# A change to a kernel

A Trainium2 kernel in raw Bass. Each change is traced through the code before it is run; then its result is given, and at the end why.

## The inputs

From the reference program:

~~~python
D_MODEL = 1024
BATCH = 1
SEQ = 256
DEPTH = 2
MEM_LEN = 256
HEAD_DIM = 64
ROPE_THETA = 10000.0
NORM_EPS = 1e-6
BLOCK = 128
SWA_HEADS = 8
SWA_KV_HEADS = 2
SWA_WINDOW = 128
MLA_HEADS = 8
MLA_Q_RANK = 384
MLA_KV_RANK = 256
MLA_NOPE_DIM = 64
MLA_ROPE_DIM = 32
MLA_V_DIM = 64
A_Q = SWA_HEADS * HEAD_DIM
A_KV = SWA_KV_HEADS * HEAD_DIM
EVEN_IN = A_Q + 2 * A_KV + MLA_Q_RANK + MLA_KV_RANK + MLA_ROPE_DIM
EVEN_SPLITS = [A_Q, A_Q + A_KV, A_Q + 2 * A_KV, A_Q + 2 * A_KV + MLA_Q_RANK,
               A_Q + 2 * A_KV + MLA_Q_RANK + MLA_KV_RANK]
EVEN_OUT = SWA_HEADS * HEAD_DIM + MLA_HEADS * MLA_V_DIM
DIL_HEADS = D_MODEL // HEAD_DIM
DIL_PATTERNS = ((128, 1), (512, 4), (2048, 16))
X_HEADS = 4
X_HEAD_DIM = 128
FFN_HIDDEN = -(-8 * D_MODEL // (3 * 256)) * 256
GRID_W = 64
CTX_LEN = 256
EPS = 1e-6
POOL_WINDOWS = (2, 4, 8, 16)
POOL_GROUPS = 4
POOL_GROUP_DIM = D_MODEL // 16
POOL_WIDTH = POOL_GROUPS * POOL_GROUP_DIM
SGU_CHUNK = 128
SGU_HEADS = 4
NA_KH = 8
def setup_inputs(seed=0):
    out = dict(first_inputs(seed))
    for name, value in second_inputs(seed + 1).items():
        if name != "x":
            out[name + "_2"] = value
    return out
def setup_inputs(seed=0):
    import zlib
    import numpy as np
    out = dict(_drawn_inputs(seed))
    spreads = {}
    factors = {'l0_mix_norm': 8.0,
     'l0_sinks': 7.463,
     'l0_q_norm': 8.0,
     'l0_kv_norm': 8.0,
     'l0_x_norm': 8.0,
     'l0_mem_norm': 8.0,
     'l0_ffn_norm': 6.231,
     'l1_mix_norm': 8.0,
     'l1_x_norm': 8.0,
     'l1_mem_norm': 8.0,
     'l1_ffn_norm': 6.571,
     'ctx_2': 21.48,
     'pool_scale_2': 2.708,
     'na_rpb_2': 7.528,
     'c_ctx_2': 8.0}
    for name, (base, spread) in spreads.items():
        noise = np.random.default_rng([zlib.crc32(name.encode()), seed]).standard_normal(out[name].shape)
        drawn = base * np.exp(spread * noise) if base else spread * noise
        out[name] = jnp.asarray(drawn.astype(out[name].dtype))
    for name, factor in factors.items():
        out[name] = (out[name] * factor).astype(out[name].dtype)
    return out
~~~

## The kernel

This version passes the check below. Parts that the changes do not touch are left out, as marked.

~~~python
from contextlib import ExitStack
import numpy as np
import concourse.bass as bass
from concourse import mybir
F32 = mybir.dt.float32
F32R = mybir.dt.float32r
I32 = mybir.dt.int32
ACT = mybir.ActivationFunctionType
ALU = mybir.AluOpType
AX = mybir.AxisListType
P = 128
D = 1024
KD = D // P
S = 256
NB = S // P
NEG = -1.0e30
EPS = 1e-6
SWA_H, MLA_H, DIL_H, X_H, NA_H = 8, 8, 16, 4, 8
FFN1 = 2816
FFN2 = 4096
BANK = 512
# ... lines 22 to 41 left out
        at = base
# ... lines 43 to 47 left out
def constants():
# ... lines 49 to 54 left out
    rot64 = np.zeros((P, P))
# ... lines 56 to 88 left out
    spread = np.zeros((P, 4, P))
# ... lines 90 to 93 left out
def masks():
# ... lines 95 to 97 left out
    swa = np.where((d >= 0) & (d <= 127), 0.0, NEG)
# ... lines 99 to 113 left out
def build(nc, A, out):
    vcol = vec_columns()
    ctx = ExitStack()
    with ctx:
        def sb(name, shape, dt=F32):
            return ctx.enter_context(nc.sbuf_tensor(name, shape, dt))
        def sem(name):
            return ctx.enter_context(nc.semaphore(name))
        XC = sb("resid", [P, KD, 2 * S])
        AT = sb("normed", [P, 2, KD, 2 * S], F32R)
# ... lines 124 to 127 left out
        WK = sb("work", [P, 6400])
        BIAS = sb("bias", [P, NB, NA_H, S])
        MASK = sb("mask", [P, 3 * BANK])
        CST = sb("cst", [P, NCONST])
        ROPE = sb("rope", [P, 4, S])
        SM = sb("scores", [P, 4, BANK])
        RSTD = sb("rstd", [P, 2 * S])
        PT = sb("probs_t", [P, 2, 2, BANK])
        VEC = sb("vec", [P, 256])
# ... lines 137 to 139 left out
        SINK = sb("sink", [P, 2, SWA_H])
        STAT = sb("stat", [P, 6, 8])
        EPSC = sb("eps", [P, 1])
# ... lines 143 to 145 left out
        PST = ctx.enter_context(nc.psum_tensor("pst", [P, BANK], F32))
# ... lines 147 to 151 left out
        SKEW = nc.dram_tensor("skew", [2, 120, 64, 127], F32, kind="Internal").ap()
        def const(name, rows=P):
            lo, hi = CONST_COLS[name]
            return CST[0:rows, lo:hi]
        ident, ones = const("ident"), const("ones")
        def view(t, base, shape, p0=0, p1=P):
            n = 1
            for x in t.shape[1:]:
                n *= x
            dims, step = [], 1
            for k in reversed(shape):
                dims.insert(0, [step, k])
                step *= k
            assert base + step <= n
            return bass.AP(tensor=t[:].tensor, offset=p0 * n + base, ap=[[n, p1 - p0]] + dims)
        TMP = view(PT, 2 * BANK, (2, BANK))
        def wk(base, *shape, **kw):
            return view(WK, base, shape, **kw)
# ... lines 170 to 182 left out
        def merged(T):
            n = 2048 // T
            a = hr(2048, n, T)
            return Pair(Rows(a.high, AT[:, 0], n), Rows(a.low, AT[:, 1], n))
        def hr(base, tiles, T):
            return Pair(view(HR, base, (tiles, T)), view(HR, 4096 + base, (tiles, T)))
        at_pair = Pair(AT[:, 0], AT[:, 1])
        nat = [wk(2048 * i, NB, D) for i in range(3)]
        raw_vec = wk(6144, 2, P)
        memt = view(BIAS, 2048, (KD, S))
        memn = view(BIAS, 0, (KD, S))
        q_t = lambda tiles, T: wk(0, tiles, T)
        k_t = lambda tiles, T: wk(2048, tiles, T)
        swa_k = wk(1024, 2, S)
        va = wk(1536, NB, P)
        kr = wk(1792, 1, S, p0=64, p1=96)
        kr_turned = wk(3328, 1, S, p0=64, p1=96)
        cq = wk(2048, 3, S)
        ckv = wk(2816, 2, S)
        sq_cq, sq_ckv = wk(3328, 3, S), wk(4096, 2, S)
        mv = wk(2048, NB, 512)
        mq = wk(4352, MLA_H, S)
        mk = view(BIAS, 2048, (MLA_H, S))
        v_dil = wk(4096, NB, D)
        v_x = wk(3072, NB, 512)
        v_na = wk(4096, 2 * NB, 512)
        sq1 = wk(4352, KD, S)
        sq_x = view(BIAS, 0, (KD, S))
        sq2 = wk(0, KD, 2 * S)
        sq_ctx, sq_row = wk(0, KD, S), wk(1024, KD, S)
        sq_last = view(SM, 0, (KD, S))
        sq_half = (wk(0, KD, S), sq_last)
        pn = wk(0, 4, S)
        u_t = lambda T: wk(1024, 2, T)
        vs = wk(2048, 4, S)
        pool_a = wk(3072, NB, 4, S)
        po = wk(5120, 2, 2 * S)
        y_t = lambda T: wk(0, KD, T)
        out_nat, out_gain = wk(0, NB, D), wk(2048, D)
        OUT_T = ((PSS[0], PSO), (PSS[1], PST))
        lines = wk(0, 2, 127, p1=120)
# ... lines 224 to 228 left out
        cqn, ckvn = hr(2048, 3, S), hr(2816, 2, S)
# ... lines 230 to 236 left out
        def part(src, base, n, at=0):
# ... lines 238 to 250 left out
        MODS = 8
# ... lines 252 to 347 left out
        pieces, raw_at, landed, after, arrivals = {}, {}, {}, {}, []
# ... lines 349 to 382 left out
        causal, swa, dil = (MASK[:, BANK * i:BANK * (i + 1)] for i in range(3))
        swa_tasks = [two_blocks(halves(q_t(4, S), h, 0, S), swa_k[64 * (h % 2):64 * (h % 2) + 64, h // 4, :],
                                swa, [va[:, b, 64 * (h // 4):64 * (h // 4) + 64] for b in range(NB)],
                                ot.tiles(h // 2, h // 2 + 1), 64, h, sink=h, past=True) for h in range(SWA_H)]
        mla_tasks = [two_blocks(mq[0:96, h, :], mk[0:96, h, :], causal,
# ... lines 388 to 412 left out
        def lots_before(tasks):
            return [sum(t["dst"] is not None for t in tasks[:i]) for i in range(len(tasks) + 1)]
        out_banks, turn_banks = {}, {}
        def out_bank(first, lot):
            return out_banks[first][lot % len(out_banks[first])]
        def prob_slots(tasks):
            wide = [MASK[:, 0:BANK], MASK[:, BANK:2 * BANK]] if tasks[0]["nq"] == 1 else []
            return [SM[:, i, :] for i in range(4)] + wide
        first_in = sem("first_in")
# ... lines 422 to 428 stand in the diff
        w_free = sem("w_free")
        rows_copied = sem("rows_copied")
        cols_full = sem("cols_full")
        cols_free = sem("cols_free")
        acc_full = sem("acc_full")
        acc_free = [sem(f"acc_free{i}") for i in range(4)]
        rope_done = sem("rope_done")
        bias_done = sem("bias_done")
        phase = sem("phase")
        chain = {e: sem("chain_" + e) for e in ("act", "dve", "pool")}
        sq_done = sem("sq_done")
# ... lines 440 to 442 left out
        val_done = sem("val_done")
# ... lines 444 to 479 left out
        def arrive(eng):
            eng.drain().then_inc(phase, 1)
# ... lines 482 to 493 left out
        sin64, cos64, sin_mla, cos_mla = (table(lambda i: ROPE[:, i, :], i) for i in range(4))
        sin_axial, cos_axial = table(const, "sin_axial"), table(const, "cos_axial")
        swa_raw = [q_t(4, S)[:, 2 * i:2 * i + 2, :] for i in range(2)] + [swa_k]
# ... lines 497 to 499 left out
        def chunks(dst, nt, T):
            per = BANK // T
            return [dst.tiles(k, min(k + per, nt)) for k in range(0, nt, per)]
# ... lines 503 to 517 left out
        def _(pe):
# ... lines 519 to 524 left out
            def take(kt, n, base=0):
                s = st["split"]
                assert order[st["unit"]][0]
                st["unit"] += 1
                st["split"] += 1
                pe.wait_ge(w_low, split_pieces[s])
                return view(WH, SLOT * (s % NSPLIT), (SLOT,)), view(WL, SLOT * (s % NSPLIT), (SLOT,))
            def grid(w, kt, n, base=0):
                return [x[:, base:base + kt * n].rearrange("p (k n) -> p k n", k=kt) for x in w]
            def used():
                split_free[st["split"] - 1] = (acc_full, st["acc"])
            def bank():
                g = st["acc"]
                st["acc"] += 1
                if g >= 4:
                    pe.wait_ge(acc_free[g % 4], g // 4)
                return PSACC[g % 4]
            def need(n):
                if n > waited[0]:
                    pe.wait_ge(stored, n)
                    waited[0] = n
            def product(dst, triples):
                n = len(triples)
                for i, ((lh, ll), (rh, rl)) in enumerate(triples):
                    mm(dst, lh, rh, start=i == 0, stop=False)
                    mm(dst, lh, rl, start=False, stop=False)
                    ins = mm(dst, ll, rh, start=False, stop=i == n - 1)
                return ins
            def arriving(groups, ready):
                kt = len(groups[0][0][1])
                for k in range(kt):
                    need(ready(k))
                    for outs in groups:
# ... lines 558 to 562 left out
                        if k == kt - 1:
                            ins.then_inc(acc_full, 1)
# ... lines 565 to 567 left out
            def side_by_side(n, src, kt=KD, ready=None):
                for i in range(n):
                    wh, wl = grid(take(kt, 2 * P), kt, 2 * P)
                    tiles = ([bank(), bank()],) if ready is not None and i == 0 else ([None], [None])
                    for n_group, group in enumerate(tiles):
                        if group[0] is None:
                            group[0] = bank()
                        for k in range(kt):
                            if ready is not None and i == 0:
                                need(ready(k))
                            high = src.high[:, k, 0:S]
                            two = both(high, src.low[:, k, 0:S])
                            for j, b in enumerate(group):
# ... lines 581 to 586 left out
                                else:
                                    mm(b[:, 0:S], wl[:, k, c], high, start=False, stop=False)
                                    ins = mm(out, wh[:, k, c], two, start=False, stop=k == kt - 1)
                                    if k == kt - 1:
                                        ins.then_inc(acc_full, 1)
                    used()
            def groups_of(groups, ready):
                if ready is None:
                    for g in groups:
                        for dst, triples in g(bank()):
                            ins = product(dst, triples)
                        ins.then_inc(acc_full, 1)
                else:
                    arriving([g(bank()) for g in groups], ready)
            def turned(w, cols, src, kt, T, M=P, ready=None):
                wh, wl = w
                def group(m):
                    return lambda b: [
                        (b[0:M, T * j:T * j + T],
                         [((wh[:, k, cols[i]:cols[i] + M], wl[:, k, cols[i]:cols[i] + M]),
                           (src.high[:, k, 0:T], src.low[:, k, 0:T])) for k in range(kt)])
                        for j, i in enumerate(m)]
                groups_of([group(m) for m in banks(len(cols), T)], ready)
# ... lines 610 to 618 left out
            def project(n, src, T=S, ready=None, m=2, kt=KD):
                for i in range(n):
                    turned(grid(take(kt, m * P), kt, m * P), [P * j for j in range(m)], src, kt, T,
                           ready=ready if i == 0 else None)
                    used()
# ... lines 624 to 662 left out
            def mean_square(sq, nt, T):
# ... lines 664 to 670 left out
                ins.then_inc(acc_full, 1)
            def spread(T, at=0, dst=PST, to=None, column=False):
                w, sel = T // 4, const("spread")
                to = at if to is None else to
                st["spread"] += 1
                pe.wait_ge(root_done, st["spread"])
                for j in range(4):
                    ins = mm(dst[:, to + w * j:to + w * j + w], sel[:, P * j:P * j + P], RSTD[:, at:at + w],
                             start=True, stop=True)
                if column:
                    for j in range(4):
                        lo = w * (j % 2)
                        ins = mm(dst[lo:lo + w, T + j // 2:T + j // 2 + 1], RSTD[:, at:at + w], sel[:, P * j:P * j + 1],
                                 start=True, stop=True)
                ins.then_inc(spread_done, 1)
            def copied(g):
                pe.wait_ge(acc_free[g % 4], g // 4 + 1)
            def rotate(raw, rot, name, g):
                copied(g)
                for r in raw:
                    rotated.setdefault(name, []).append(st["acc"])
                    st["rope"] += 1
                    b = bank()
                    p0, n = r.start_partition(), r.shape[0]
                    for j in range(r.shape[1]):
                        ins = mm(b[p0:p0 + n, S * j:S * j + S], rot[p0:p0 + n, p0:p0 + n], r[:, j, :],
                                 start=True, stop=True)
                    ins.then_inc(acc_full, 1)
            def attention(tasks, mods=0, lead=None, tail=None, keys=None, ropes=None, late=None):
# ... lines 700 to 748 left out
                for j in range(pairs + 2):
                    if 0 < j <= pairs:
                        turn(2 * j - 2)
                    if j + 1 < pairs:
# ... lines 753 to 755 left out
                        if j + 1 == late:
                            pe.wait_ge(rope_done, st["rope"])
# ... lines 758 to 776 left out
            def heads_product(stores):
# ... lines 778 to 788 left out
                def rest():
                    part(3, KD).then_inc(acc_full, 1)
# ... lines 791 to 813 left out
            def last_product(src, step):
# ... lines 815 to 832 left out
                ins.then_inc(acc_full, 1)
# ... lines 834 to 840 left out
            def turn_in(src):
                for j in range(4):
# ... lines 843 to 847 left out
                    ins.then_inc(acc_full, 1)
# ... lines 849 to 854 left out
            nc.tensor.transpose(b[:, 128:244], raw_vec[0:116, 1, :], ident[0:116, 0:116]).then_inc(acc_full, 1)
# ... lines 856 to 859 left out
            for l in range(2):
                ready = one_by_one() if l else by_tile(S)
                st["store"] += 4
                if l == 0:
                    project(1, at_pair, ready=ready)
                    pe.wait_ge(mem_in, 16)
                    turn_in(nat[1])
                    project(1, at_pair)
                    mean_square(sq_x, KD, S)
                    project(1, at_pair)
                    spread(S, at=S)
                    pe.wait_ge(ctx_in, 16)
                    turn_in(nat[2])
                    wh, wl = w = grid(take(8, 160), 8, 160)
                    b = bank()
                    for t in range(NB):
                        c = slice(P * t, P * t + P)
                        product(b[:, c], [((AT[:, 0, k, c], AT[:, 1, k, c]), (wh[:, k, 0:P], wl[:, k, 0:P]))
                                          for k in range(KD)])
                    product(b[0:96, S:2 * S], [((wh[:, k, 64:160], wl[:, k, 64:160]),
                                                (AT[:, 0, k, 0:S], AT[:, 1, k, 0:S])) for k in range(KD)])\
                        .then_inc(acc_full, 1)
# ... lines 882 to 903 stand in the diff
                            c = slice(P * t, P * t + P)
                            b = bank()
                            product(b[:].rearrange("p (h d) -> p h d", h=8),
# ... lines 907 to 913 stand in the diff
                        out.append(st["acc"])
                        if i < 8:
                            project(1, at_pair, ready=ready if i == 0 else None)
                        else:
                            values(1)
                        if i == 0:
                            mean_square(sq1, KD, S)
                        elif i == 1:
                            spread(S, column=True)
                        else:
                            rotate(dil_raw[i - 2:i - 1], const("rot64"), "dil", out[i - 2])
                    values(1)
                    attention(dil_tasks, MODS, lead=lambda: values(1), tail=heads_product)
                pe.wait_ge(cols_free, st["pair"])
                side_by_side(3, ot)
                project(1, at_pair.tokens(S, 2 * S))
# ... lines 930 to 953 left out
                        st["store"] += tiles // 2
# ... lines 955 to 965 left out
            for l in range(2):
                T = 2 * S if l == 0 else S
                blocks = list(range(T // P))
                if l == 0:
# ... lines 970 to 981 left out
                    ins.then_inc(acc_full, 1)
# ... lines 983 to 994 left out
                ins.then_inc(acc_full, 1)
# ... lines 996 to 1003 left out
                for s in range(T // S):
# ... lines 1005 to 1010 left out
                    ins.then_inc(acc_full, 1)
                if l:
                    spread(S, at=S)
                for s in range(T // S):
# ... lines 1015 to 1019 left out
                    ins.then_inc(acc_full, 1)
                pe.wait_ge(ln_done, 4 if l == 0 else 6)
                for s in range(T // S):
# ... lines 1023 to 1031 left out
                    ins.then_inc(acc_full, 1)
# ... lines 1033 to 1047 left out
                attention(na_tasks(l), 0 if l else MODS, lead=lambda: values(1, blocks=[0, 1, 2, 3]), tail=gate_tail,
                          keys=st["acc"] - 3, ropes=st["rope"] - 1)
# ... lines 1050 to 1091 left out
                        st["store"] += tiles * T // BANK
# ... lines 1093 to 1116 left out
        def _(pool):
# ... lines 1118 to 1121 left out
            def skew():
# ... lines 1123 to 1129 left out
                for i in range(16):
                    pool.wait_ge(w_low, split_pieces[ffn_split[0] + 2 * i - 1])
                    l, j = i // 8, i % 8
                    src = bass.AP(tensor=WK[:].tensor, offset=127 * l, ap=[[6400, 120], [0, 8], [1, 127]])
                    pool.dma_start(SKEW[l][:, 8 * j:8 * j + 8, :], src).then_inc(skew_w, 16)
            def rope(raw, cosv, name):
                for g, r in zip(rotated[name], raw):
                    pool.wait_ge(acc_full, g + 1)
                    nc.gpsimd.tensor_tensor(r, r, cosv(r), ALU.mult).then_inc(rot_done, 1)
                    st["rot"] += 1
                    pool.wait_ge(rot_done, st["rot"])
            def attention(tasks, lead=None):
                slots, first = prob_slots(tasks), st["task"]
                for n, t in enumerate(tasks):
                    if n == 2 and lead is not None:
                        lead()
                    pool.wait_ge(inv_done, first + n + 1)
                    p = slots[n % len(slots)][:, 0:t["first"]]
                    nc.gpsimd.tensor_scalar(p, p, STAT[:, n % len(slots), 6:7], None, ALU.mult).then_inc(p_done, 1)
                st["task"] += len(tasks)
            def bias(l):
                if l == 0:
                    pool.wait_ge(skew_w, 16 * 18)
                for r in range(4):
                    for i in range(4):
                        src = bass.AP(tensor=SKEW.tensor, offset=(l * 120 + i + 7 - r) * 64 * 127 + 63,
                                      ap=[[126, 64], [15 * 64 * 127, NA_H], [1, 64]])
                        dst = BIAS[64 * (r % 2):64 * (r % 2) + 64, r // 2, :, 64 * i:64 * i + 64]
                        pool.dma_start(dst, src).then_inc(bias_in, 16)
                pool.wait_ge(bias_in, 16 * 16 * (l + 1))
                win = const("window")
                for i in range(NB * NA_H):
# ... lines 1162 to 1167 stand in the diff
            skew()
            rope(dil_raw, cos64, "dil")
            attention(dil_tasks)
            st["task"] += X_H
            pool.wait_ge(o_full, st["task"])
            for l in range(2):
                if l:
                    pool.wait_ge(max_done, st["task"])
                nc.gpsimd.memset(wpool, 0.0).then_inc(pad_zero, 1)
                bias(l)
                rope(na_raw(2 * S if l == 0 else S), cos_axial, f"na{l}")
                attention(na_tasks(l))
        @block.scalar
        def _(act):
            st = {"phase": 0, "chain": 0, "acc": 0, "task": 0, "sig": 0, "split": 0, "store": 0, "res": [], "lot": 0,
                  "pair": 0, "roots": 0}
            go = lambda: fence(act, st)
            for done, src, dst in (
# ... lines 1186 to 1190 left out
                act.dma_start(dst, src).then_inc(done, 16)
            def bank():
                g = st["acc"]
                st["acc"] += 1
                act.wait_ge(acc_full, g + 1)
                return PSACC[g % 4], acc_free[g % 4]
            def split(n=1):
                for _ in range(n):
                    s = st["split"]
                    if s >= len(split_ids):
                        return
                    st["split"] += 1
                    u = split_ids[s]
                    if s >= NSPLIT:
                        act.wait_ge(*split_free[s - NSPLIT])
                    for n, (w0, nw, _) in enumerate(pieces[u]):
                        act.wait_ge(w_full[landed[u, n][0]], landed[u, n][1])
                        r = raw_at[u, n]
                        nc.scalar.activation(WH[:, s % NSPLIT, w0:w0 + nw], RAW[:, r:r + nw], ACT.Copy)\
                            .then_inc(w_high, 1)
            def copy_out(dst, src=lambda b: b[:, 0:BANK], scale=1.0):
                b, free = bank()
                nc.scalar.activation(dst, src(b), ACT.Copy, scale=scale).then_inc(free, 1)
# ... lines 1214 to 1216 left out
            def squares(src, sq, nt, T, res=False):
                nc.scalar.activation(SCRATCH[:, st["roots"] % 11:st["roots"] % 11 + 1], EPSC[:], ACT.Sqrt)
                st["roots"] += 1
                for k in range(nt):
                    if res:
                        g = st["res"][k * len(st["res"]) // nt]
                        act.wait_ge(acc_free[g % 4], g // 4 + 1)
                    nc.scalar.activation(sq[:, k, 0:T], src[:, k, 0:T], ACT.Square).then_inc(sq_done, 1)
            def residual_squares(units, sq, T, gain=None):
# ... lines 1226 to 1228 left out
                for u in range(units):
                    if u < units - 1:
                        split()
                    for i in range(n * u // units, n * (u + 1) // units):
                        g = st["acc"] + i
                        act.wait_ge(acc_free[g % 4], g // 4 + 1)
                        for k in range(KD * i // n, KD * (i + 1) // n):
                            nc.scalar.activation(sq[:, k, 0:T], XC[:, k, 0:T], ACT.Square,
                                                 scale=1.0 if gain is None else gain[:, k:k + 1]).then_inc(sq_done, 1)
# ... lines 1238 to 1242 left out
            def gained_highs(units, gain, n=4):
                nc.scalar.activation(SCRATCH[:, st["roots"] % 11:st["roots"] % 11 + 1], EPSC[:], ACT.Sqrt)
                st["roots"] += 1
                for u in range(units):
                    if u < units - 1:
                        split()
                    for i in range(n * u // units, n * (u + 1) // units):
# ... lines 1250 to 1252 left out
                        for k in tiles:
                            st["store"] += 1
                            nc.scalar.activation(at_pair.high[:, k, 0:S], XC[:, k, 0:S], ACT.Copy,
                                                 scale=VEC[:, gain + k:gain + k + 1]).then_inc(high_done, 1)
# ... lines 1257 to 1259 left out
            def root(nt, T, at=0, bias=EPSC):
                b, free = bank()
                w = T // 4
                nc.scalar.activation(RSTD[:, at:at + w], b[:, 0:w], ACT.Sqrt, scale=1.0 / (nt * P),
                                     bias=bias[:]).then_inc(free, 1)
            def tmp_like(i, d):
                return view(PT, BANK * (2 + i % 2), tuple(d.shape[1:]))
            def highs(dsts, ready=None):
                for d in dsts:
                    i = st["store"]
                    st["store"] += 1
                    if ready is None:
                        st["val"] = st.get("val", 0) + 1
                        act.wait_ge(val_done, st["val"])
                    else:
                        act.wait_ge(*ready)
                    nc.scalar.activation(d.high, tmp_like(i, d.high), ACT.Copy).then_inc(high_done, 1)
            def shifted_highs(l, which, T, dsts=None, s0=0, k=0):
                for d in norm_chunks(T) if dsts is None else dsts:
# ... lines 1279 to 1281 left out
                    act.wait_ge(val_done, st["val"])
# ... lines 1283 to 1290 left out
            def shape(n):
                return lambda b: b[:, 0:BANK].rearrange("p (a n) -> p a n", a=n)
            shape2 = shape(2)
            def attention(tasks, mods=0, lead=None):
# ... lines 1295 to 1339 left out
            def merged_high(T, k):
                st["store"] += 1
                st["val"] += 1
                act.wait_ge(val_done, st["val"])
                nc.scalar.activation(merged(T).high[:, k, 0:T], y_t(T)[:, k, :], ACT.Copy).then_inc(high_done, 1)
# ... lines 1345 to 1358 left out
            nc.scalar.activation(VEC[:, 128:244], b[:, 128:244], ACT.Copy).then_inc(free, 1)
# ... lines 1360 to 1364 left out
            for l in range(2):
                if l == 0:
# ... lines 1367 to 1370 left out
                    copy_out(swa_raw[1], shape2, 64 ** -0.5)
                    split()
                    root(KD, S, at=S)
                    f = vcol["final_norm"]
                    nc.scalar.activation(ROOTED, VEC[:, f:f + KD], ACT.Square).then_inc(gain_done, 1)
                    nc.scalar.activation(EPS2, EPSC[:], ACT.Square).then_inc(gain_done, 1)
                    act.wait_ge(gain_done, 2)
                    nc.scalar.activation(ROOTED, ROOTED, ACT.Sqrt, bias=EPSC[:]).then_inc(gain_done, 1)
                    copy_out(swa_raw[2], shape2)
                    split()
                    turned_in(XC[:, :, S:2 * S])
                    highs(mem_chunks()[0:2])
                    b, free = bank()
                    nc.scalar.activation(va, b[:, 0:S].rearrange("p (a n) -> p a n", a=2), ACT.Copy)
                    nc.scalar.activation(kr[:, 0, :], b[64:96, S:2 * S], ACT.Copy).then_inc(free, 1)
                    split()
                    highs(mem_chunks()[2:4])
# ... lines 1388 to 1411 stand in the diff
                    def mla_lead():
                        for i in range(4):
                            copy_out(mk[0:64, 2 * i:2 * i + 2, :], lambda b: shape2(b)[0:64])
                        st["acc"] += 5
                        for i in range(NB):
                            copy_out(mv[:, i, :])
                        split()
                    attention(swa_tasks + mla_tasks, MODS, lead=mla_lead)
                else:
# ... lines 1421 to 1423 left out
                    root(KD, S)
                    split(3)
                    for i in range(4):
                        highs(mem_chunks()[i:i + 1])
# ... lines 1428 to 1662 left out
        def _(dve):
# ... lines 1664 to 1667 left out
            pending = []
            BIG = 3.0e38
            def link(ins):
                st["chain"] += 1
                ins.then_inc(chain["dve"], 1)
                dve.wait_ge(chain["dve"], st["chain"])
            def bank():
                g = st["acc"]
                st["acc"] += 1
                dve.wait_ge(acc_full, g + 1)
                return PSACC[g % 4], acc_free[g % 4]
            def own(free):
                dve.wait_ge(free, (st["acc"] - 1) // 4 + 1)
            def split(n=1):
                for _ in range(n):
                    s = st["split"]
                    if s >= len(split_ids):
                        return
                    st["split"] += 1
                    u = split_ids[s]
                    done = split_pieces[s] - len(pieces[u])
                    for n, (w0, nw, _) in enumerate(pieces[u]):
                        dve.wait_ge(w_high, done + n + 1)
                        r, c = raw_at[u, n], slice(w0, w0 + nw)
                        V.tensor_tensor(WL[:, s % NSPLIT, c], RAW[:, r:r + nw], WH[:, s % NSPLIT, c].bitcast(F32),
                                        ALU.subtract).then_inc(w_low, 1)
                        raw_free[u, n] = (w_low, done + n + 1)
            def tmp_like(i, d):
                return view(PT, BANK * (2 + i % 2), tuple(d.shape[1:]))
            def low():
                i, d, shifts = pending.pop(0)
                dve.wait_ge(high_done, i + 1)
                t, high = tmp_like(i, d.low), d.high.bitcast(F32)
# ... lines 1701 to 1707 left out
            def room():
                while len(pending) > 1:
                    low()
                i = st["store"]
                st["store"] += 1
                if i >= 2:
                    dve.wait_ge(stored, i - 1)
                return i
            def flush():
                while pending:
                    low()
# ... lines 1719 to 1724 left out
            def spreaded():
                st["spread"] += 1
                dve.wait_ge(spread_done, st["spread"])
            def rstd(T, at=0):
                inverted(T, at)
                spreaded()
            def norm(src, dsts, T, gain, at=0, halfway=None, lead=None):
                rstd(T, at)
                k = 0
                for n, d in enumerate(dsts):
                    if lead is not None and n == 2:
                        lead()
                    if halfway is not None and 2 * n == len(dsts) + 1:
                        flush()
                        halfway()
                    i = room()
                    t = tmp_like(i, d.high)
                    for j in range(d.high.shape[1]):
                        ins = V.scalar_tensor_tensor(t[:, j, :], src[:, k, 0:T], VEC[:, gain + k:gain + k + 1],
                                                     PST[:, at:at + T], ALU.mult, ALU.mult)
                        k += 1
# ... lines 1746 to 1751 stand in the diff
                    if gain is None:
                        ins = V.tensor_tensor(dst[:, k, :], src[:, k, 0:S], PST[:, at:at + S], ALU.mult)
                    else:
                        ins = V.scalar_tensor_tensor(dst[:, k, :], src[:, k, 0:S], VEC[:, gain + k:gain + k + 1],
                                                     PST[:, at:at + S], ALU.mult, ALU.mult)
                link(ins)
            def mod_gain(l, which):
                gcol = vcol[f"norm{which + 1}_g_2"] + 8 * l
                m = 48 * l + 24 * which + 8
                for s in range(2):
                    link(V.scalar_tensor_tensor(MGAIN[:, which, :, s], MODC[:, m:m + 8, s], 1.0,
                                                VEC[:, gcol:gcol + 8], ALU.add, ALU.mult))
            def mod_tiles(l, which, dsts, T, s0=0, k=0, hold=False):
                for d in dsts:
                    i = room()
                    t = tmp_like(i, d.high)
                    parts = [(k + j, j, s) for j in range(d.high.shape[1]) for s in range(T // S)]
# ... lines 1769 to 1772 left out
                    ins.then_inc(val_done, 1)
# ... lines 1774 to 1793 left out
            def times_row(dst, g, scale=1.0):
                dve.wait_ge(acc_full, g + 1)
                V.scalar_tensor_tensor(dst, PSACC[g % 4][:].rearrange("p (a n) -> p a n", a=2), scale, RROW2, ALU.mult,
                                       ALU.mult).then_inc(acc_free[g % 4], 1)
            def memory(l, lo=0, hi=4):
                gain = vcol[f"l{l}_mem_norm"]
                for n, d in list(enumerate(mem_chunks()))[lo:hi]:
# ... lines 1801 to 1805 left out
                    ins.then_inc(val_done, 1)
# ... lines 1807 to 1827 left out
            def turned(ins):
                st["turned"] += 1
                ins.then_inc(rope_done, 1)
                dve.wait_ge(rope_done, st["turned"])
            def key_turned():
                b, free = bank()
                V.tensor_tensor(kr_turned[:, 0, :], b[64:96, 0:S], sin_mla(kr)[:, 0, :], ALU.mult).then_inc(free, 1)
# ... lines 1835 to 1840 left out
            def rope(raw, sinv):
                dve.wait_ge(stored, st["store"])
                for i, r in enumerate(raw):
                    b, free = bank()
                    p0, n = r.start_partition(), r.shape[0]
                    m = r.shape[1]
                    rot = b[p0:p0 + n, 0:S * m].rearrange("p (a n) -> p a n", a=m)
                    tmp = TMP[p0:p0 + n, 0, 0:S * m].rearrange("p (a n) -> p a n", a=m)
                    V.tensor_tensor(tmp, rot, sinv(r), ALU.mult).then_inc(free, 1)
                    st["rot"] += 1
                    dve.wait_ge(rot_done, st["rot"])
                    own(free)
                    turned(V.tensor_tensor(r, r, tmp, ALU.add))
            def final_tiles(u):
# ... lines 1855 to 1857 left out
                for t in (1, 0):
# ... lines 1859 to 1861 left out
                    V.tensor_tensor(out_nat[:, t, c], OUT_T[t][u // 2][:, S * (u % 2):S * (u % 2) + S], out_gain[:, c],
                                    ALU.mult).then_inc(fin_y, 1)
# ... lines 1864 to 1899 left out
            def attention(tasks, mods=0, lead=None, both=False, between=()):
# ... lines 1901 to 1908 left out
                def maxima(j):
# ... lines 1910 to 1913 left out
                    if tasks[a]["nq"] == 1:
                        for n in (a, a + 1):
                            st["chain"] += 1
                            fold(n, 0, BIG, 2).then_inc(chain["dve"], 1)
                        for n in (a, a + 1):
                            dve.wait_ge(chain["dve"], st["chain"] - a - 1 + n)
                            fold(n, 1, STAT[:, n % len(slots), 2:3], 0).then_inc(max_done, 1)
                    else:
                        for n in (a, a + 1):
                            h = tasks[n]["sink"]
                            low = BIG if h is None else SINK[:, 1, h:h + 1]
                            fold(n, 0, low, 0)
                            fold(n, 1, low, 1).then_inc(max_done, 1)
                def inverse(n):
# ... lines 1928 to 1935 left out
                    if both:
                        p = slots[n % len(slots)][:, 0:S]
                        V.tensor_scalar(p, p, stat[:, 6:7], None, ALU.mult).then_inc(p_done, 1)
                    p, c = slots[n % len(slots)][:, S:2 * S], 5 + t["nq"]
                    V.tensor_scalar(p, p, stat[:, c:c + 1], None, ALU.mult).then_inc(p_done_dve, 1)
                def output(n):
                    d = tasks[n]["dst"]
                    if d is not None:
                        dve.wait_ge(high_done, st["store"] + 1)
                        st["store"] += 1
                        V.tensor_tensor(d.low[:, 0, :], out_bank(first, lots[n])[:, 0:S],
                                        d.high[:, 0, :].bitcast(F32), ALU.subtract).then_inc(stored, 1)
# ... lines 1948 to 1976 left out
            def angle(i):
                if i == 0:
                    dve.wait_ge(const_in, 32)
                    link(V.tensor_copy(posf, SM[:, 2, 0:S].bitcast(I32)))
                f = const("freq64" if i < 2 else "freq_mla")
                ang = ROPE[:, i, :]
                quarter = 0.25 if i % 2 else 0.0
                link(V.tensor_scalar(ang, posf, f, None, ALU.mult))
                link(V.tensor_scalar(turns, ang, float(1 / (2 * np.pi)), quarter, ALU.mult, ALU.add))
                link(V.tensor_scalar(turns, turns, MAGIC, None, ALU.add))
                link(V.tensor_scalar(turns, turns, MAGIC, None, ALU.subtract))
                for c in (C1, C2, C3):
                    link(V.scalar_tensor_tensor(ang, turns, -c, ang, ALU.mult, ALU.add))
                if i % 2:
                    link(V.tensor_scalar(ang, ang, float(np.pi / 2), None, ALU.add))
                link(V.tensor_scalar(ang, ang, 3.1415925, -3.1415925, ALU.min, ALU.max))
                if i == 3:
                    V.tensor_copy(STAT[:, 0, 0:1], ROPE[:, 0, 0:1]).then_inc(angles, 1)
            st["acc"] += 1
            for k in range(KD):
                g = st["acc"] + k // 2
                dve.wait_ge(acc_free[g % 4], g // 4 + 1)
                V.tensor_tensor(sq_x[:, k, :], XC[:, k, 0:S], XC[:, k, 0:S], ALU.mult).then_inc(sq_done, 1)
            st["acc"] += 4
            for l in range(2):
                if l == 0:
                    norm(XC, norm_chunks(S), S, vcol["l0_mix_norm"], lead=split)
                    split()
                    angle(0)
                    split()
                    angle(1)
                    split()
                    st["acc"] += 6
# ... lines 2010 to 2028 stand in the diff
                              between=(key_turned, key_spread))
                    st["acc"] += 2
                else:
                    g = st["acc"]
                    st["acc"] += 1
                    split()
                    inverted(S)
                    split()
                    rooted_row(column=True)
# ... lines 2038 to 2062 left out
                gain = vcol[f"l{l}_ffn_norm"]
# ... lines 2064 to 2071 left out
                for kind, c in ffn_turns:
                    tiles = FFN_CHUNKS[c][1]
                    if kind == "in":
                        for m in range(0, tiles, 2):
# ... lines 2076 to 2090 left out
                            V.tensor_tensor(TMP[:, i % 2, :].rearrange("p (a n) -> p a n", a=2), gate,
                                            b[:].rearrange("p (a n) -> p a n", a=2), ALU.mult).then_inc(free, 1)
# ... lines 2093 to 2122 left out
            for l in range(2):
# ... lines 2124 to 2142 left out
                for b in range(nb):
                    V.tensor_scalar(vs[:, b, :], vs[:, b, :], BN[:, b, 6:7], BN[:, b, 8:9], ALU.subtract,
                                    ALU.mult).then_inc(ln_done, 1)
# ... lines 2146 to 2159 left out
                for s in range(T // S):
# ... lines 2161 to 2164 left out
                    V.tensor_scalar(t[:, 1, :], b[:, S:2 * S], VEC[:, ps + 1:ps + 2], None, ALU.mult).then_inc(free, 1)
# ... lines 2166 to 2169 left out
                for s in range(T // S):
# ... lines 2171 to 2173 left out
                    V.tensor_tensor(TMP[:, i % 2, :].rearrange("p (a n) -> p a n", a=2),
                                    b[:, 0:BANK].rearrange("p (a n) -> p a n", a=2),
                                    u_t(T)[:, :, c], ALU.mult).then_inc(free, 1)
# ... lines 2177 to 2190 left out
                for b3 in range(3):
                    for m in range(KD):
# ... lines 2193 to 2204 left out
                        V.tensor_tensor(tmp if b3 else y, SM[:, i % 2, 0:T], b[:, 0:T], ALU.mult).then_inc(free, 1)
                        if b3:
                            own(free)
                            ins = V.tensor_tensor(y, y, tmp, ALU.add)
                            if b3 == 2:
                                ins.then_inc(val_done, 1)
# ... lines 2211 to 2229 left out
                for kind, c in ffn2_turns(T):
# ... lines 2231 to 2233 left out
                    if kind == "in":
                        for m in range(0, tiles, 2):
# ... lines 2236 to 2238 left out
                            if l:
# ... lines 2240 to 2249 left out
                                V.scalar_tensor_tensor(TMP[:, i % 2, :], s, 0.0, s, ALU.max, ALU.mult)\
                                    .then_inc(val_done, 1)
# ... lines 2252 to 2308 left out
            for j in range(2):
# ... lines 2310 to 2312 left out
                V.tensor_scalar(y, y, RCOL[:, 0:1], None, ALU.mult).then_inc(fin_half, 1)
            assert st["split"] == len(split_ids)
        @block.sync
        def _(sp):
# ... lines 2317 to 2328 left out
            for at, i in enumerate(landing):
# ... lines 2330 to 2338 left out
                for n, (_, words, parts) in enumerate(pieces[i]):
# ... lines 2340 to 2346 left out
                    for width, col, src in parts:
                        piece = RAW[:, r:r + words].rearrange("p (k n) -> p k n", n=width)
                        sp.dma_start(piece[:, :, col:col + src.shape[2]], src).then_inc(full, 16)
# ... lines 2350 to 2378 left out
~~~

## The check

Each version is built for the chip and then run in the instruction-level simulator with its race detector on. The run must end, and the outputs must be finite and agree with the reference within bounds. A version can fail by a data race, a semaphore race, a deadlock, NaN or inf, wrong values, a read of memory that it has not written, or a refusal by the build. The simulator fills memory that was never written with NaN and refuses most reads of bytes that still belong to an earlier tile.

## Change 1, to the kernel above

~~~diff
--- before.py
+++ after.py
@@ -422,7 +422,7 @@
         const_in = sem("const_in")
         x_in, mem_in, ctx_in = sem("x_in"), sem("mem_in"), sem("ctx_in")
         masks_in = sem("masks_in")
-        angles = sem("angles")
+        angles, sin_done = sem("angles"), sem("sin_done")
         w_full = [sem(f"w_full{i}") for i in range(NFULL)]
         w_high = sem("w_high_done")
         w_low = sem("w_low_done")
@@ -882,22 +882,33 @@
                     used()
                     project(1, at_pair)
                     project(1, at_pair, m=1)
-                    project(1, at_pair)
                     mean_square(sq_cq, 3, S)
+                    w, b = grid(take(KD, 256), KD, 256), bank()
+                    for m in range(2):
+                        c = slice(P * m, P * m + P)
+                        ins = product(b[:, S * m:S * m + S],
+                                      [((w[0][:, k, c], w[1][:, k, c]),
+                                        (at_pair.high[:, k, 0:S], at_pair.low[:, k, 0:S])) for k in range(KD)])
+                        if m == 0:
+                            spread(S)
+                    ins.then_inc(acc_full, 1)
+                    used()
+                    pe.wait_ge(const_in, 32)
+                    rotate(swa_raw, const("rot64"), "swa", st["acc"] - 3)
+                    st["store"] += 2
+                    need(st["store"])
+                    w = grid(take(3, 576), 3, 576)
+                    turned(w, [96 * h for h in range(4)], cqn, 3, S, M=96)
                     mean_square(sq_ckv, 2, S)
-                    spread(S)
-                    pe.wait_ge(const_in, 32)
-                    rotate(swa_raw, const("rot64"), "swa", st["acc"] - 1)
+                    turned(w, [96 * h for h in range(4, 6)], cqn, 3, S, M=96)
+                    used()
                     spread(S, at=S)
-                    st["store"] += 3
-                    need(st["store"])
-                    turned(grid(take(3, 576), 3, 576), [96 * h for h in range(6)], cqn, 3, S, M=96)
-                    used()
                     turned(grid(take(3, 192), 3, 192), [0, 96], cqn, 3, S, M=96)
                     used()
                     heads = lambda x, k: x[:, k, :].rearrange("p (h d) -> p h d", h=8)[:, :, 64:128]
                     def mla_lead():
                         wh, wl = w = grid(take(2, 1024), 2, 1024)
+                        need(st["store"])
                         turned(w, [P * h for h in range(8)], ckvn, 2, S)
                         rotate(mla_raw, const("rot_mla"), "mla", st["acc"] - 5)
                         for t in range(NB):
@@ -907,7 +918,9 @@
                                     [((ckvn.high[:, k, c], ckvn.low[:, k, c]), (heads(wh, k), heads(wl, k)))
                                      for k in range(2)]).then_inc(acc_full, 1)
                         used()
-                    attention(swa_tasks + mla_tasks, MODS, lead=mla_lead, tail=heads_product, late=SWA_H // 2)
+                    st["store"] += 1
+                    attention(swa_tasks + mla_tasks, MODS, lead=mla_lead, tail=heads_product, late=SWA_H // 2,
+                              keys=st["acc"] - 3)
                 else:
                     out = []
                     for i in range(10):
@@ -1162,6 +1175,7 @@
                     pool.wait_ge(w_low, split_pieces[bias_split[l] + i])
                     row = BIAS[:, i // NA_H, i % NA_H, :]
                     nc.gpsimd.tensor_tensor(row, row, win, ALU.add).then_inc(bias_done, 1)
+            pool.wait_ge(sin_done, 1)
             rope(swa_raw, cos64, "swa")
             attention(swa_tasks + mla_tasks, lead=lambda: rope(mla_raw, cos_mla, "mla"))
             st["task"] += X_H
@@ -1388,24 +1402,24 @@
                     copy_out(cq[:, 0:2, :], shape2)
                     split()
                     copy_out(cq[:, 2, :], lambda b: b[:, 0:S])
-                    split()
-                    copy_out(ckv, shape2)
-                    split()
+                    squares(cq, sq_cq, 3, S)
+                    root(3, S)
                     c = vcol["c_2"]
                     nc.scalar.activation(SILC[:, :, 0:2].rearrange("p k s -> p s k"),
                                          VEC[:, c:c + 16].rearrange("p (s k) -> p s k", s=2), ACT.Silu)
                     act.wait_ge(angles, 1)
-                    nc.scalar.activation(ROPE[:], ROPE[:], ACT.Sin)
-                    act.drain().then_inc(chain["act"], 1)
-                    act.wait_ge(chain["act"], 1)
-                    squares(cq, sq_cq, 3, S)
+                    nc.scalar.activation(ROPE[:], ROPE[:], ACT.Sin).then_inc(sin_done, 1)
+                    split()
+                    highs(chunks(cqn, 3, S))
+                    copy_out(ckv, shape2)
                     squares(ckv, sq_ckv, 2, S)
-                    root(3, S)
+                    split()
+                    st["acc"] += 3
+                    for i in range(2):
+                        copy_out(mq[0:96, 2 * i:2 * i + 2, :], lambda b: shape2(b)[0:96], 96 ** -0.5)
                     root(2, S, at=S)
-                    st["acc"] += 3
-                    highs(chunks(cqn, 3, S) + chunks(ckvn, 2, S))
-                    for i in range(3):
-                        copy_out(mq[0:96, 2 * i:2 * i + 2, :], lambda b: shape2(b)[0:96], 96 ** -0.5)
+                    copy_out(mq[0:96, 4:6, :], lambda b: shape2(b)[0:96], 96 ** -0.5)
+                    highs(chunks(ckvn, 2, S))
                     split()
                     copy_out(mq[0:96, 6:8, :], lambda b: shape2(b)[0:96], 96 ** -0.5)
                     split()
@@ -1746,6 +1760,17 @@
                     ins.then_inc(val_done, 1)
                     pending.append((i, d, None))
                 flush()
+            def gain_tiles(src, dsts, T, gain, at=0):
+                k = 0
+                for d in dsts:
+                    i = room()
+                    t = tmp_like(i, d.high)
+                    for j in range(d.high.shape[1]):
+                        ins = V.scalar_tensor_tensor(t[:, j, :], src[:, k, 0:T], VEC[:, gain + k:gain + k + 1],
+                                                     PST[:, at:at + T], ALU.mult, ALU.mult)
+                        k += 1
+                    ins.then_inc(val_done, 1)
+                    pending.append((i, d, None))
             def plain_norm(src, dst, gain=None, at=0):
                 rstd(S, at)
                 for k in range(KD):
@@ -2010,19 +2035,28 @@
                     plain_norm(memt, memn, at=S)
                     split()
                     memory(0, 0, 2)
+                    angle(2)
+                    angle(3)
                     split()
                     memory(0, 2, 4)
-                    angle(2)
-                    split()
-                    angle(3)
-                    split(2)
-                    st["acc"] += 9
+                    split()
                     dve.wait_ge(masks_in, 32)
                     V.tensor_scalar(SINK[:, 1, :], SINK[:, 0, :], -1.0, None, ALU.mult)
-                    norm(cq, chunks(cqn, 3, S), S, vcol["l0_q_norm"])
-                    norm(ckv, chunks(ckvn, 2, S), S, vcol["l0_kv_norm"], at=S)
-                    rope(swa_raw, sin64)
                     st["acc"] += 8
+                    rstd(S)
+                    gain_tiles(cq, chunks(cqn, 3, S), S, vcol["l0_q_norm"])
+                    split()
+                    flush()
+                    st["acc"] += 1
+                    dve.wait_ge(sin_done, 1)
+                    rope(swa_raw[0:1], sin64)
+                    split()
+                    rope(swa_raw[1:3], sin64)
+                    st["acc"] += 2
+                    rstd(S, S)
+                    gain_tiles(ckv, chunks(ckvn, 2, S), S, vcol["l0_kv_norm"], at=S)
+                    flush()
+                    st["acc"] += 2 + 4
                     split()
                     attention(swa_tasks + mla_tasks, MODS,
                               lead=lambda: rope(mla_raw[0:4], sin_mla),
~~~

### Trace

1. Hunks in the diff's order.
 - Semaphore `sin_done` is added.
 - PE, layer 0: `mean_square(sq_cq)` moves ahead of the ckv product. `spread(S)` sits between that product's two halves. Then come the swa rotation (3 banks), four cqn columns, `mean_square(sq_ckv)`, two more columns, `spread(S, at=S)` and the last two columns. The `need` for ckvn moves into `mla_lead`, and attention gets `keys=`.
 - Pool: waits for `sin_done` before the swa rope.
 - ACT: `squares`, `root`, `copy_out(ckv)`, `highs` and the mq copies are reordered. The drain after Sin goes.
 - DVE: new `gain_tiles`; the norms are split around the swa ropes; the `st["acc"]` skips change.

2. Bank numbering on PE. Call the cq[0:2] bank g. The new sequence is: cq[0:2] g, cq[2] g+1, cq mean square g+2, ckv g+3, rotations g+4 to g+6, columns 0-3 g+7 and g+8, ckv mean square g+9, columns 4-5 g+10, columns 6-7 g+11. The `mla_lead` banks start at g+12.

3. ACT against that list: copies take g and g+1, `root(3, S)` g+2, `copy_out(ckv)` g+3. `st["acc"] += 3` passes g+4 to g+6. Two mq copies take g+7 and g+8, `root(2, S, at=S)` g+9, mq 4:6 g+10, mq 6:8 g+11. Every number agrees.

4. DVE against that list. Before g it passes swa_k (1), `turn_in` (4) and va/kr (1). `st["acc"] += 8` therefore ends at g+2. A further `+= 1` and then `rope` must start at g+4. Does this disagree? The `inverted` body is left out, but the earlier skip of 9 followed by two norms had to reach g+5+... in the old order: 6 + cq, cq, ckv = 9, then two mean squares, then rotation. So `inverted` consumes one bank number. With that, 8 + 1 + 1 = 10, which is g+4. After the ropes, g+7 plus 2 is g+9, `rstd` takes it, and 2 + 4 passes g+10, g+11 and the four mk banks, ending at g+16. PE's MLA rotation starts at g+12+4 = g+16. The counts agree.

5. Rotation wait. `rotate(swa_raw, ..., st["acc"] - 3)` runs with `st["acc"]` at g+4, so `copied(g+1)` waits for the cq[2] copy. ACT is strict FIFO according to the Trainium skill's TensorE page, and all swa copies precede that copy. The slot's next use is g+5, issued later by the same PE queue, so the count cannot be met by another increment. `const_in` is still waited on. Closed.

6. Does `spread(S)` inside the ckv product block? It waits for `root_done`, fed by DVE after ACT's `root(3, S)` at g+2. That root precedes `copy_out(ckv)` on ACT, and `mean_square(sq_cq)` has already raised `acc_full` to g+3. PE later needs the g+3 bank free at g+7; ACT's `highs(chunks(cqn, 3, S))` needs only DVE's `val_done`, which needs `spread_done`. No circle shows. The product accumulates in its own bank while spread writes PST, a different tensor.

7. PST reuse. DVE reads PST[:, 0:256] in `gain_tiles(cq...)`. The second spread writes PST[:, 256:512] in the same bank. It waits for the root released by `rstd(S, S)`, which DVE issues after the cq tiles and their `flush()`. That keeps PE out of the bank.

8. Sin table. ACT's Sin increments `sin_done`; DVE and Pool each wait for 1 before their ropes, and `angles` still guards Sin after `angle(3)`. The later ropes come after those waits on each queue. The removed drain loses no reader.

9. Store counts. cqn has 3 tiles at 2 per chunk, so 2 stores; ckvn has 1. PE adds 2 before its cqn columns, then 1 before attention, and `mla_lead` calls `need(st["store"])` before reading ckvn. ACT's `highs` calls make 2 and 1. `rope` waits `stored` before using TMP, and `gain_tiles` uses `room()`. These close. Splits: ACT drops two and adds two; DVE drops three (one, then `split(2)`) and adds three.

10. WORK columns, since the mq copies now precede the ckv mean square. `sq_cq, sq_ckv = wk(3328, 3, S), wk(4096, 2, S)` gives sq_ckv columns 4096 to 4607: tile 0 is 4096-4351 and tile 1 is 4352-4607. `mq = wk(4352, MLA_H, S)` starts at 4352, with heads 0 and 1 at 4352-4863. So head 0 of mq is exactly tile 1 of sq_ckv, on partitions 0 to 95.

11. Is the overlap live? ACT runs `squares(ckv, sq_ckv, 2, S)`, then `copy_out(mq[0:96, 0:2, :], ...)`, which waits only for `acc_full` >= g+8, raised when PE finishes columns 0-1. PE then still has columns 2-3 in g+8, and only afterwards `mean_square(sq_ckv, 2, S)` in g+9, which reads 4352-4607.

12. Could any wait separate them? ACT's copy would have to wait until g+9 is full, but its wait is for g+8. In the other direction PE's `bank()` for g+9 waits for slot g+5, freed by DVE's rope, not for an mq copy. `mean_square`'s own wait lines are left out; whatever they hold on `sq_done`, it cannot make ACT hold back its earlier write. Even a PE wait that put the read after the write would feed it query values instead of squares. In the old order `root(2, S, at=S)` preceded every mq copy on ACT, and it required the mean square to be full; that protection is gone for the first two copies.

13. Weighing. Bank counts, splits, Sin ordering and PST all close. The ACT write of mq head 0 and the PE read of sq_ckv tile 1 touch the same bytes with nothing ordering them. Corrupted ckv scaling would also give wrong values, but the detector meets the unordered pair first. The forecast is a data race in SBUF.

Verdict before the run: it fails with a data race (chance of passing: 4 in 100).

### Result

The version failed with a data race.

~~~text
RaceCondition: Single-core race (core 0)
READ(work) without proper synchronization with prior op WRITE(work) which is Activation instruction #60, but this READ is only synchronized with Activation instructions through #57.
Prior Instruction I-14666 : ACT Activation wait:S[acc_full]>=20 out=[dt.float32@work_set+2048:[[6400, 128], [1, 512]]] in=[dt.float32@acc3_set:[[512, 128], [1, 512]], 0, 1, 0] func=ActivationFunctionType.Copy  update:S[acc_free3]++1
Current Instruction I-14675 : ACT Activation out=[dt.float32@work_set+3328:[[6400, 128], [1, 256]]] in=[dt.float32@work_set+2048:[[6400, 128], [1, 256]], 0, 1, 0] func=ActivationFunctionType.Square  update:S[sq_done]++1
~~~

## Trying a fix

The earlier write is ACT's cq[:, 0:2] copy at work+2048, which waited for acc_full 20, so g is 19. The later read is squares' first Square, whose queue is synchronized only through #57. ACT's former chain["act"] wait covered cq and ckv; removing it leaves both copy-to-Square hand-offs open. Step 8 missed this; step 5's FIFO argument does not supply the completion wait. A wait on acc_free of the last copy before each squares call supplies it without delaying Sin.

Steps 10 to 12 hold as a second fault, not the reported one: mq 4352-4607 is sq_ckv's second tile. Moving sq_ckv to 3840-4351 keeps the early mq copies. Its overlap with sq_cq's last tile is safe because root(3, S) waited for PE's cq mean square.

~~~diff
--- before.py
+++ after.py
@@ -200,5 +200,5 @@
         cq = wk(2048, 3, S)
         ckv = wk(2816, 2, S)
-        sq_cq, sq_ckv = wk(3328, 3, S), wk(4096, 2, S)
+        sq_cq, sq_ckv = wk(3328, 3, S), wk(3840, 2, S)
         mv = wk(2048, NB, 512)
         mq = wk(4352, MLA_H, S)
@@ -1403,4 +1403,5 @@
                     split()
                     copy_out(cq[:, 2, :], lambda b: b[:, 0:S])
+                    act.wait_ge(acc_free[(st["acc"] - 1) % 4], (st["acc"] - 1) // 4 + 1)
                     squares(cq, sq_cq, 3, S)
                     root(3, S)
@@ -1413,4 +1414,5 @@
                     highs(chunks(cqn, 3, S))
                     copy_out(ckv, shape2)
+                    act.wait_ge(acc_free[(st["acc"] - 1) % 4], (st["acc"] - 1) // 4 + 1)
                     squares(ckv, sq_ckv, 2, S)
                     split()
~~~

Each new wait counts an increment of a copy already issued on the same queue, so neither can deadlock, and each orders the copies before the Squares. The moved squares end at 4352, where mq begins, and reuse sq_cq only after its reader finished. Bank, store and split counts stay unchanged. The remaining risk is in left-out lines: what attention does with keys and the store count before mla_lead, or another reader that leaned on the removed drain. A pass is likelier than not. Chance of passing: 77 in 100.

The patched version passed the check.

The pass confirms that the two waits and the new place of `sq_ckv` suffice in the simulator (not run on a chip). The patch cures the reported fault; no run left out the second wait or the move, so neither is proven necessary. "without delaying Sin" is wrong: Sin is issued after `squares(cq, sq_cq, 3, S)` on ACT, so it stands behind the first wait. Given up: Square tiles 0 and 1 also wait for the cq[2] copy.

## Why change 1 failed

A read by ACT of SBUF bytes that ACT wrote needs a wait or an explicit drain that shows the write complete; the check does not accept issue order on ACT alone. The deleted `act.drain()` and its wait supplied it before the change.

Chip harm is unclear. The Trainium skill's VectorE page measures stale same-engine reads, mostly on VectorE, and says one intervening VectorE op removes them; here the cq[2] copy and a Sqrt stand between the pair.

The trace in hindsight. The forecast was right, but by a wrong cause: steps 10 to 12 decided it on mq against `sq_ckv`, while the message names the cq copy and its Square.

Step 8 is false: "The removed drain loses no reader." It lost the Squares of cq (3 tiles) and of ckv (2 tiles), all issued after that drain and wait in the passing kernel.

The second fault looks real from the printed code, because the first two mq copies no longer follow `root(2, S, at=S)`. No message names it. The patched version does not have it, since `sq_ckv` now ends where mq begins. Step 4 inferred the left-out `inverted`, and step 12 left open the unseen waits in `mean_square`. The patched version keeps every count of step 4 and passes, which supports that inference; the waits in `mean_square` stay unsettled.

To carry over. When a change deletes an engine's drain and wait, or moves work ahead of them, list every later read on that same engine of data it wrote earlier, and find for each a wait or an explicit drain that shows the write complete, the wait for example on the writer's own completion increment or, as the patch does for the cq[:, 0:2] copy, on that of a later compute instruction of the same in-order queue.
